# A change to a kernel

A Trainium2 kernel in Tile. Each change is traced through the code before it is run; then its result is given, and at the end why.

## The inputs

From the reference program:

~~~python
D_MODEL = 1024
BATCH = 1
SEQ = 1024
DEPTH = 1
DEC_BATCH = 8
DEC_SEQ = 1
PAST_LEN = 2048
PAGE_SIZE = 128
HEAD_DIM = 64
ATTN_PATTERNS = ((128, 1), (512, 4), (2048, 16))
N_PATTERNS = len(ATTN_PATTERNS)
ATTN_HG = 8
WIN_KEYS = 128
ATTN_QKV = N_PATTERNS * 3 * ATTN_HG * HEAD_DIM
ATTN_OUT = ATTN_HG * HEAD_DIM
ROPE_THETA = 10000.0
ATTN_SCALE = HEAD_DIM ** -0.5
NEG_INF = -1e30
SSD_INNER = D_MODEL
SSD_HEADDIM = 64
SSD_HEADS = SSD_INNER // SSD_HEADDIM
SSD_GROUPS = 2
SSD_HPG = SSD_HEADS // SSD_GROUPS
SSD_STATE = 128
SSD_CONV = 4
SSD_CONV_DIM = SSD_INNER + 2 * SSD_GROUPS * SSD_STATE
SSD_CHUNK = 128
MIX_IN = ATTN_QKV + SSD_INNER + SSD_CONV_DIM + SSD_HEADS
MIX_OUT = ATTN_OUT + SSD_INNER
FFN_HIDDEN = -(-8 * D_MODEL // (3 * 256)) * 256
NORM_EPS = 1e-6
kernel_name = 'hymba_ssd_dilated_swa_decoder_step'
_first_inputs = setup_inputs
_narrow_inputs = setup_inputs
~~~

The reference program's inputs, by name, type and shape:

~~~text
x_prompt: float32 [1, 1024, 1024]
x_sample: float32 [8, 1, 1024]
cache_kv_w128: float32 [1, 8, 128, 2, 8, 64]
cache_kv_w512: float32 [1, 8, 512, 2, 8, 64]
cache_kv_w2048: float32 [1, 8, 2048, 2, 8, 64]
state_conv: float32 [1, 8, 3, 1536]
state_ssm: float32 [1, 8, 16, 64, 128]
norm_mix_pre: float32 [1, 1024]
norm_mix_post: float32 [1, 1024]
norm_ffn_pre: float32 [1, 1024]
norm_ffn_post: float32 [1, 1024]
w_in: float32 [1, 1024, 7184]
w_out: float32 [1, 1536, 1024]
conv_w: float32 [1, 4, 1536]
conv_b: float32 [1, 1536]
dt_bias: float32 [1, 16]
a_log: float32 [1, 16]
d_skip: float32 [1, 16]
ssd_norm_w: float32 [1, 1024]
w_ffn_in: float32 [1, 1024, 5632]
w_ffn_out: float32 [1, 2816, 1024]
~~~

## The kernel

This version passes the check below. Parts that the changes do not touch are left out, as marked.

~~~python
from contextlib import ExitStack, contextmanager
import numpy as np
import concourse.bass as bass
import concourse.tile as tile
from concourse import mybir
F32 = mybir.dt.float32
F32R = mybir.dt.float32r
AF = mybir.ActivationFunctionType
ALU = mybir.AluOpType
AX = mybir.AxisListType
PSUM = bass.MemoryType.PSUM
DRAM = bass.MemoryType.DRAM
P = 128
D = 1024
S = 1024
NB = 8
T = S + NB
KT = D // P
CW = T // 3
CH = [(i * CW, (i + 1) * CW) for i in range(3)]
CL = [(0, 388), (388, 776), (776, T)]
LW = 388
GAP = ((1, 1, 3), (1, 1, 4), (2, 4, 8))
HID = 2816
HT = HID // P
NG = 3
WIN = (128, 512, 2048)
DIL = (1, 4, 16)
PKW = tuple(min(w, S) for w in WIN)
HP = 4
PAST = 2048
EPS = 1e-6
HB = T // 4
CACHE = ((4, 0), (4, 1), (4, 2), (5, 0), (5, 2), (6, 1), (7, 0), (7, 2))
RATE = (0.35, 0.43)
NEG = -1e30
SCALE = 0.125
PC_NORM = 0
PC_CW = PC_NORM + 5 * 8
PC_CB = PC_CW + 48
PC_DS = PC_CB + 12
PC_N = PC_DS + 8
MIX_PRE, MIX_POST, FFN_PRE, FFN_POST, SSD_NORM = range(5)
def trunk(tc, a, o):
# ... lines 45 to 47 left out
    def prio(kind):
        old, tc.cur_priority = tc.cur_priority, ctr[kind]
        yield
        ctr[kind], tc.cur_priority = tc.cur_priority, old
    es = ExitStack()
    def pool(stack, name, bufs=1, space=None, side=None):
        kw = {}
        if space is not None:
            kw["space"] = space
        if side is not None:
            kw["side"] = side
        return stack.enter_context(tc.tile_pool(name=name, bufs=bufs, **kw))
    const = pool(es, "const", side="left")
    rowp = pool(es, "row", 2, side="left")
    actp = pool(es, "act", 16, side="left")
# ... lines 63 to 68 left out
    pst = pool(es, "pst", 1, PSUM)
    psn = pool(es, "psn", 1, PSUM)
    dram = pool(es, "dram", 1, DRAM)
    def dtile(name, shape):
        return dram.tile(shape, F32, name=name)
    def side_ps(name="sp"):
        return pss.tile([P, 512], F32, tag="sp", name=name)
    def att_ps(name="ap"):
        p = {"sps": psa, "nps": psn}.get(name, pst)
        return p.tile([P, 512], F32, tag="ap", name=name)
# ... lines 79 to 96 left out
    def after(ins, first):
        tc.add_manual_dep(ins.ins, first.ins.name,
                          mybir.DependencyInfo(mybir.DependencyClass.Sync, mybir.DependencyReason.DATA),
                          reason="order")
    def behind(ins, prev):
        tc.add_manual_dep(ins.ins, prev.ins.name,
                          mybir.DependencyInfo(mybir.DependencyClass.NoSync, mybir.DependencyReason.DATA),
                          reason="order")
    def next_copy(ins):
        pace[1] += pace[0]
        if copies and pace[1] >= 1:
            pace[1] -= 1
            d, s = copies.pop()
            after(nc.sync.dma_start(out=d, in_=s), ins)
    ident = const.tile([P, P], F32, name="ident")
    ones = const.tile([P, P], F32, name="ones")
    par = const.tile([P, PC_N], F32, name="par")
    dat = const.tile([P, HP * NB], F32, name="dat")
    epst = const.tile([P, 1], F32, name="epst")
    def nw(which, k):
        c = PC_NORM + which * 8 + k
        return par[:, c:c + 1]
    nload = [0]
    def load_w(src, cols, share=False, kind="w"):
        with prio(kind):
            wr = wrp.tile([P, 1024], F32, tag="wr", name="wr")
            wh = whp.tile([P, 1024], F32R, tag="wh", name="wh")
            wl = wlp.tile([P, 1024], F32R, tag="wl", name="wl")
            nc.sync.dma_start(out=wr[:, :cols], in_=src)
            nload[0] += 1
            if nload[0] == 1:
                for q in range(4):
                    qs = slice(q * 256, (q + 1) * 256)
                    nc.gpsimd.tensor_scalar(out=wh[:, qs], in0=wr[:, qs], scalar1=1.0, scalar2=0.0, op0=ALU.mult,
                                            op1=ALU.add)
                    nc.gpsimd.tensor_tensor(out=wl[:, qs], in0=wr[:, qs], in1=wh[:, qs], op=ALU.subtract)
            elif share == 2:
                nc.scalar.copy(wh[:, :cols], wr[:, :cols])
                nc.gpsimd.tensor_tensor(out=wl[:, :cols], in0=wr[:, :cols], in1=wh[:, :cols], op=ALU.subtract)
            elif share and nload[0] % 2:
                nc.scalar.copy(wh[:, :cols], wr[:, :cols])
                nc.vector.tensor_tensor(out=wl[:, :cols], in0=wr[:, :cols], in1=wh[:, :cols], op=ALU.subtract)
            else:
                nc.scalar.copy(wh[:, :cols], wr[:, :cols])
                nc.vector.tensor_tensor(out=wl[:, :cols], in0=wr[:, :cols], in1=wh[:, :cols], op=ALU.subtract)
        return wh, wl
    def unit(ps, w, hs, ls, c, ch=CH):
        wh, wl = w
        c0, c1 = ch[c]
        n = len(hs)
        with prio("main"):
            for k in range(n):
                ws = slice(k * P, (k + 1) * P)
                for j, (x, y) in enumerate(((wh, hs[k]), (wl, hs[k]), (wh, ls[k]))):
                    last = nc.tensor.matmul(ps, x[:, ws], y[:, c0:c1], start=(k == 0 and j == 0),
                                            stop=(k == n - 1 and j == 2))
        return last
    gpools = [psg]
    ngp = [0]
    def gps(name="g", cw=CW):
        q = gpools[ngp[0] % len(gpools)]
        ngp[0] += 1
        if q is psg:
            return q.tile([P, 512], F32, tag="g", name=name)[:, :cw]
        return q.tile([P, 512], F32, tag="sp" if q is pss else "ap", name=name)[:, :cw]
    def gemm(src, cols, hs, ls, evac, cc=(0, 1, 2), share=False, ends=None):
        w = load_w(src, cols, share)
        for c in cc:
            ps = gps()
            last = unit(ps, w, hs, ls, c)
            if ends:
                ends[0][ends[1], c] = last
            with prio("evac"):
                next_copy(evac(c, ps))
        return last
    def rms(src_ps, dst):
        nc.scalar.activation(out=dst, in_=src_ps, func=AF.Sqrt, bias=epst, scale=1.0 / D)
        nc.vector.reciprocal(dst, dst)
# ... lines 175 to 181 left out
    xh = [actp.tile([P, T], F32R, tag="act", name=f"xh{k}") for k in range(KT)]
    xl = [actp.tile([P, T], F32R, tag="act", name=f"xl{k}") for k in range(KT)]
    with ExitStack() as ps0:
        xp = pool(ps0, "xp", 3, side="left")
        sp = pool(ps0, "sqp", 3, side="left")
        for c, (c0, c1) in enumerate(CH):
            xc = xp.tile([P, KT, CW], F32, tag="xc", name="xc")
            with prio("evac"):
                ssq = side_ps("ssq")
                for k in range(KT):
                    nc.sync.dma_start(out=xc[:, k], in_=a["xT"][k, :, c0:c1])
                    sq = sp.tile([P, CW], F32, tag="sq", name="sq")
                    nc.scalar.activation(out=sq, in_=xc[:, k], func=AF.Square)
                    nc.tensor.matmul(ssq[:, :CW], ones, sq, start=(k == 0), stop=(k == KT - 1))
                r = sp.tile([P, CW], F32, tag="r", name="r")
# ... lines 197 to 206 left out
    def scaled(dst, ps, c, r):
        c0, c1 = CH[c]
        return nc.vector.tensor_tensor(out=dst, in0=ps, in1=r[:dst.shape[0], c0:c1], op=ALU.mult)
# ... lines 210 to 233 left out
    cos = rc.tile([P, T], F32, name="cos")
    sin = rc.tile([P, T], F32, name="sin")
    mask = ac.tile([P, 2 * P], F32, name="mask")
    mask2 = ac.tile([P, P], F32, name="mask2")
    dec = [const.tile([P, NG, HP, NB], F32, name=f"dec{i}") for i in range(3)]
    mx = ac.tile([P, NG, 8, 8], F32, name="mx")
    ngm = ac.tile([P, NG, 8, 8], F32, name="ngm")
    den = ac.tile([P, NG, 8, 8], F32, name="den")
# ... lines 242 to 251 left out
    tri = sc.tile([P, P], F32, name="tri")
    dtb = sc.tile([P, 144], F32, name="dtb")
    alog = sc.tile([P, 144], F32, name="alog")
    wdt = rawp.tile([P, KT, 16], F32, tag="raw", name="wdt")
    wdth = sc.tile([P, KT, 32], F32R, name="wdth")
    cst = sc.tile([P, 12, NB, 3], F32, name="cst")
    xd = sc.tile([P, 12, NB], F32, name="xd")
    cd_ = sc.tile([P, 12, NB], F32, name="cdc")
    ct_ = sc.tile([P, 12, NB], F32, name="ctc")
    pcv = sc.tile([P, 12, 3], F32, name="pcv")
# ... lines 262 to 267 left out
    def cw(m, j):
        c = PC_CW + m * 4 + j
        return par[:, c:c + 1]
    for m in range(12):
        xb = swpp.tile([P, 3 + T], F32, tag="swp", name="xb")
        with prio("evac"):
            nc.gpsimd.memset(xb[:, 0:3], 0.0)
        def ev(c, ps, xb=xb):
            c0, c1 = CH[c]
            return nc.scalar.copy(xb[:, 3 + c0:3 + c1], ps)
# ... lines 278 to 290 left out
        with prio("side"):
            cv = rawp.tile([P, T], F32, tag="raw", name="cv")
# ... lines 293 to 307 left out
        def bc8(x):
            return x.unsqueeze(2).to_broadcast([P, 12, NB])
# ... lines 310 to 321 left out
    dtT = rawp.tile([32, T], F32, tag="raw", name="dtT")
    for c, (c0, c1) in enumerate(CH):
        ps = gps("dps")
# ... lines 325 to 336 left out
    def small(name, n=144):
        return sc.tile([P, n], F32, name=name)
    with prio("side"):
# ... lines 340 to 373 left out
        cst_sb = csp.tile([16, 8, P], F32, tag="e", name="cst_sb")
# ... lines 375 to 383 left out
        for i, src in ((0, dt), (1, s1)):
            dex = csp.tile([NB, 16, 64], F32, tag="e", name="dex")
# ... lines 386 to 390 left out
        ddt = sc.tile([P, 2, KT, NB], F32, name="ddt")
        nc.vector.tensor_copy(ddt.rearrange("p i k b -> p (i k b)"), dtp[:, :P])
        dtx = sc.tile([P, KT, NB], F32, name="dtx")
# ... lines 394 to 396 left out
        bcr = sc.tile([32, P], F32, name="bcr")
        nc.vector.tensor_copy(bcr, btp[:32, :P])
        nc.sync.dma_start(out=bcr_d, in_=bcr)
        yd = sc.tile([P, KT, NB], F32, name="yd")
    def ssm_decode(g, hf):
        bs = slice(hf * 4, hf * 4 + 4)
        bcb = []
        for j in (g, 2 + g):
            t = xgp.tile([P, 4, P], F32, tag="xg", name="bd")
# ... lines 406 to 410 left out
        for k in range(g * 4, g * 4 + 4):
            hs = sdp.tile([P, 4, P], F32, tag="xdt", name="hs")
            tm = sdp.tile([P, 4, P], F32, tag="xdd", name="tm", bufs=1)
# ... lines 414 to 422 left out
    hst = sc.tile([P, 2, 512], F32, name="hst")
    def ssd(c, g):
        ts = slice(c * P, (c + 1) * P)
        hc = slice(c * 16 + g * 8, c * 16 + g * 8 + 8)
        def b64(x):
            return x[:, hc].unsqueeze(2).to_broadcast([P, 8, 64])
        def v64(x):
            return x.rearrange("p (h x) -> p h x", h=8)
        xg = xgp.tile([P, 4, P], F32, tag="xg", name="xg")
        nc.sync.dma_start(out=xg, in_=xs_d[g * 4:g * 4 + 4, :, ts].rearrange("q p t -> p q t"))
        bg = xgp.tile([P, 2, P], F32, tag="bg", name="bg")
        nc.sync.dma_start(out=bg, in_=bc_d.rearrange("(i g) p t -> g p i t", g=2)[g][:, :, ts])
        e = csp.tile([P, 8, P], F32, tag="e", name="e")
# ... lines 436 to 441 left out
        xdt = sdp.tile([P, 512], F32, tag="xdt", name="xdt")
        xdd = sdp.tile([P, 512], F32, tag="xdd", name="xdd", bufs=1)
# ... lines 444 to 448 left out
        gm = sdp.tile([P, P], F32, tag="gm", name="gm")
        bt = sdp.tile([P, P], F32, tag="bt", name="bt")
        nc.vector.tensor_tensor(out=gm, in0=gb[:, 0:P], in1=tri, op=ALU.mult)
        nc.scalar.copy(bt, gb[:, P:2 * P])
        if c:
            eb = sdp.tile([P, 4, P], F32, tag="eb", name="eb")
# ... lines 455 to 487 left out
    with prio("side"):
# ... lines 489 to 494 left out
        t8 = sc.tile([P, KT, NB], F32, name="t8")
# ... lines 496 to 500 left out
    def perm(x, g, j):
        if g == 0:
            return x[:, j * P:(j + 1) * P]
        if g == 1:
            r, m = j // 2, j % 2
            return x[:, 0:S].rearrange("p (i r) -> p r i", r=4)[:, r, m * P:(m + 1) * P]
        return x[:, j * P:(j + 1) * P]
    def porder(x, g):
        d = DIL[g]
        if d == 1:
            return x[:, 0:S]
        return x[:, 0:S].rearrange("p (i r) -> p r i", r=d)
    def pview(x, g):
        d = DIL[g]
        if d == 1:
            return x[:, 0:S]
        return x[:, 0:S].rearrange("p (r i) -> p r i", r=d)
    def proj_raw(mt):
        rw = rawp.tile([P, T], F32, tag="raw", name="rw")
        def ev(c, ps, rw=rw):
            c0, c1 = CH[c]
            return nc.scalar.copy(rw[:, c0:c1], ps)
        gemm(a["w_in"][mt], 1024, xh, xl, ev)
        return rw
    def do_v(g, hp):
        rw = proj_raw(g * 12 + 8 + hp)
        with prio("side"):
            nc.sync.dma_start(out=o[f"pv{g}"][hp], in_=rw[:, S - PKW[g]:S])
            nc.vector.tensor_copy(dec[2][:, g, hp], rw[:, S:T])
            vt = vtp.tile([P, 8, P], F32, tag="vt", name="vt")
            if g == 2:
                vp = swpp.tile([P, 3 + T], F32, tag="swp", name="vp")
# ... lines 533 to 541 left out
    def do_qk(g, hp, which):
        rw = proj_raw(g * 12 + 4 * which + hp)
        with prio("side"):
            sw = swpp.tile([P, 3 + T], F32, tag="swp", name="sw")
# ... lines 546 to 551 left out
            qr = qp.tile([P, S], F32, tag="qr", name="qr")
# ... lines 553 to 561 left out
    def attend(g, hp, qr, kr, vt):
        nh = nhp.tile([P, S], F32, tag="nh", name="nh")
        for j in range(8):
# ... lines 565 to 579 left out
            sm = smp.tile([P, 2, 2 * P], F32, tag="sm", name="sm")
# ... lines 581 to 599 left out
            pt = ptp.tile([P, 4, P], F32, tag="pt", name="pt")
# ... lines 601 to 606 left out
                nps = att_ps("nps")
# ... lines 608 to 621 left out
    def pattern(g):
# ... lines 623 to 628 left out
        with prio("side"):
            stt = ac.tile([P, 8, 16], F32, name=f"stt{g}")
# ... lines 631 to 648 left out
    with prio("side"):
        bones = dcp.tile([P, 2], F32, name="bones")
# ... lines 651 to 653 left out
        prod = dcp.tile([P, NG, HP * NB], F32, name="prod")
        sal = dcp.tile([32, 2, NG, 129], F32, name="sal")
    def dec_scores(g):
        nc.vector.tensor_tensor(out=prod[:, g], in0=dec[0][:, g].rearrange("p h b -> p (h b)"),
                                in1=dec[1][:, g].rearrange("p h b -> p (h b)"), op=ALU.mult)
        rows = dcp.tile([NB, 3, 512], F32, tag="rows", name="rows")
# ... lines 660 to 666 left out
        scs = dcp.tile([P, 2, HP, NB], F32, tag="scs", name=f"scs{g}")
        for b in range(NB):
            kt = ckp.tile([P, 512], F32, tag="kv", name="kt")
            nc.sync.dma_start(out=kt, in_=a[f"cache{g}"][b].rearrange("(k r) c -> r k c", r=DIL[g])[0, :, 0:512])
            qb = qbp.tile([P, 512], F32, tag="qb", name="qb")
# ... lines 672 to 689 left out
    with prio("side"):
        dec_scores(2)
        dmx = dcp.tile([32, 2], F32, name="dmx")
        dde = dcp.tile([32, 2], F32, name="dde")
# ... lines 694 to 706 left out
        for g in range(NG):
            pn = dcp.tile([32, 2, 64], F32, name=f"pn{g}")
# ... lines 709 to 715 left out
        dpt = const.tile([P, NG, 2, 32], F32, name="dpt")
        nc.vector.tensor_copy(dpt.rearrange("p g h x -> p (g h x)"), pnp[:, P:P + 192])
        dnv = const.tile([P, NG, HP * NB], F32, name="dnv")
# ... lines 719 to 731 left out
    QT = 256
    cvp = pool(rst, "cvp", 6, side="right")
    ah = cap.tile([P, HP, T], F32R, name="ah")
    al = cap.tile([P, HP, T], F32R, name="al")
    with prio("late"):
        sn = []
        for g in range(NG):
            t = cap.tile([P, 8, 16], F32, name=f"sn{g}")
            nc.sync.dma_start(out=t, in_=st_d[g].rearrange("(n i) f -> i n f", i=P))
            sn.append(t)
        mm = cap.tile([P, 8, 8], F32, name="mm")
        md = cap.tile([P, 8, 8], F32, name="md")
        mt_ = cap.tile([P, 8, 8], F32, name="mt_")
# ... lines 745 to 747 left out
        for g in range(NG):
            t = cap.tile([P, 8, 8], F32, name=f"wg{g}")
            nc.vector.tensor_tensor(out=t, in0=sn[g][:, :, 0:8], in1=mm, op=ALU.subtract)
            nc.scalar.activation(out=t, in_=t, func=AF.Exp, scale=SCALE)
            wg.append(t)
            if g == 0:
                nc.vector.tensor_tensor(out=md, in0=t, in1=sn[g][:, :, 8:16], op=ALU.mult)
# ... lines 755 to 758 left out
        wo = cap.tile([P, NG, 8, 8], F32, name="wo")
        wtp = side_ps("wtp")
        for g in range(NG):
            nc.vector.tensor_tensor(out=wo[:, g].rearrange("p h n -> p n h"), in0=wg[g], in1=md, op=ALU.mult)
            nc.tensor.transpose(wtp[:64, g * P:(g + 1) * P], wo[:, g].rearrange("p h n -> p (h n)"), ident)
        wts = cap.tile([64, NG, P], F32, name="wts")
        nc.scalar.copy(wts.rearrange("r g t -> r (g t)"), wtp[:64, :NG * P])
        nc.sync.dma_start(out=w_d.rearrange("g h (n t) -> (h n) g t", t=P), in_=wts)
        for q in range(S // QT):
            for hp in range(HP):
                qs = slice(q * QT, (q + 1) * QT)
                nt = mgp.tile([P, NG, QT], F32, tag="nt", name="nt")
                nc.sync.dma_start(out=nt, in_=n_d[:, hp, :, qs].rearrange("g p t -> p g t"))
                wt = mgp.tile([P, NG, QT], F32, tag="wt", name="wt")
                for h in range(2):
                    nc.sync.dma_start(out=wt[h * 64:(h + 1) * 64],
                                      in_=w_d[:, 2 * hp + h, qs].unsqueeze(0).to_broadcast([64, NG, QT]))
                nc.gpsimd.tensor_tensor(out=nt, in0=nt, in1=wt, op=ALU.mult)
                nc.vector.tensor_tensor(out=nt[:, 0], in0=nt[:, 0], in1=nt[:, 1], op=ALU.add)
# ... lines 778 to 780 left out
    with prio("side"):
        rt = rowp.tile([P, T], F32, tag="row", name="rt")
        acc = gp.tile([P, T], F32, tag="acc", name="acc", bufs=1)
    yg = []
    zlast, zts = {}, []
    for k in range(KT):
        if k == 4:
            gpools[:] = [psg, pss]
        zt = gp.tile([P, T], F32, tag="zt", name="zt")
        def ev(c, ps, zt=zt):
            c0, c1 = CH[c]
            return nc.scalar.copy(zt[:, c0:c1], ps)
        zts.append(zt)
        gemm(a["w_in"][36 + k], 1024, xh, xl, ev, ends=(zlast, k))
        with prio("side"):
            yt = mixp.tile([P, T], F32, tag="mix", name=f"yg{k}")
            nc.sync.dma_start(out=yt, in_=y_d[k])
        with prio("evac"):
            nc.scalar.activation(out=zt, in_=zt, func=AF.Silu)
            nc.vector.tensor_tensor(out=yt, in0=yt, in1=zt, op=ALU.mult)
            yg.append(yt)
            if k == 0:
                nc.scalar.activation(out=acc, in_=yt, func=AF.Square)
            else:
                nc.scalar.activation(out=zt, in_=yt, func=AF.Square)
                if k < KT - 2:
                    nc.gpsimd.tensor_tensor(out=acc, in0=acc, in1=zt, op=ALU.add)
    with prio("late"):
        sel = cap.tile([P, NB * NB], F32, name="sel")
        nc.vector.memset(sel, 0.0)
        nc.vector.memset(sel[:, 0:NB * NB:NB + 1], 1.0)
        ops = att_ps("nps")
        for b in range(NB):
            vts = []
            for g in range(NG):
                vt = cvp.tile([P, 512], F32, tag="cv", name="cvt")
                nc.sync.dma_start(out=vt, in_=a[f"cache{g}"][b].rearrange("(k r) c -> r k c", r=DIL[g])[0, :, 512:1024])
                pw = dpt[:, g].rearrange("p h (x b) -> p b x h", b=NB)[:, b].unsqueeze(3)
                v4 = vt.rearrange("p (x h d) -> p x h d", x=HP, h=2)
                (nc.gpsimd if g else nc.vector).tensor_tensor(out=v4, in0=v4, in1=pw.to_broadcast([P, HP, 2, 64]),
                                                              op=ALU.mult)
                vts.append(vt)
            nc.vector.tensor_tensor(out=vts[0], in0=vts[0], in1=vts[1], op=ALU.add)
            nc.vector.tensor_tensor(out=vts[0], in0=vts[0], in1=vts[2], op=ALU.add)
            behind(nc.tensor.matmul(ops[:NB], sel[:, b * NB:(b + 1) * NB], vts[0], start=(b == 0), stop=(b == NB - 1)),
                   zlast[CACHE[b]])
        osb = cvp.tile([NB, 512], F32, tag="cv", name="osb")
        nc.scalar.copy(osb, ops[:NB])
        otp = att_ps("nps")
        for hp in range(HP):
            nc.tensor.transpose(otp[:, hp * NB:(hp + 1) * NB], osb[:, hp * P:(hp + 1) * P], ident[:NB, :NB])
# ... lines 832 to 840 left out
    with prio("evac"):
        for k in range(KT):
            sh.append(actp.tile([P, T], F32R, tag="act", name=f"sh{k}"))
            sl.append(actp.tile([P, T], F32R, tag="act", name=f"sl{k}"))
        for cs_ in (slice(0, 2 * CW), slice(2 * CW, T)):
            for k in range(KT):
                hi, lo = sh[k][:, cs_], sl[k][:, cs_]
                nc.scalar.activation(out=hi, in_=yg[k][:, cs_], func=AF.Copy, scale=nw(SSD_NORM, k))
                nc.vector.scalar_tensor_tensor(out=lo, in0=yg[k][:, cs_], scalar=nw(SSD_NORM, k), in1=hi,
                                               op0=ALU.mult, op1=ALU.subtract)
    gpools.append(psa)
    ngp[0] = 0
    mix = [mixp.tile([P, T], F32, tag="mix", name=f"mix{m}") for m in range(KT)]
    def ssm_ev(m):
        return lambda c, ps: scaled(mix[m][:, CH[c][0]:CH[c][1]], ps, c, rt)
    def ssm_w(m, share=False):
        return load_w(a["w_out"][m][:, 512:1536], 1024, share)
    ws = [ssm_w(m) for m in range(2)]
    pq = [[gps() for c in range(2)] for m in range(2)]
    with prio("main"):
        for k in range(KT):
            for m in range(2):
                for j in range(3):
                    for c in range(2):
                        ins = nc.tensor.matmul(pq[m][c], ws[m][j == 1][:, k * P:(k + 1) * P],
                                         (sl if j == 2 else sh)[k][:, CH[c][0]:CH[c][1]],
                                         start=(k == 0 and j == 0), stop=(k == KT - 1 and j == 2))
                        if (k, m, j, c) == (3, 1, 2, 1):
                            middle = ins
    with prio("evac"):
        for c, (c0, c1) in enumerate(CH):
            sp_ = att_ps("ptp")
            behind(nc.tensor.matmul(sp_[:, :CW], ones, acc[:, c0:c1], start=True, stop=False), middle)
            for i in (KT - 2, KT - 1):
                nc.tensor.matmul(sp_[:, :CW], ones, zts[i][:, c0:c1], start=False, stop=(i == KT - 1))
            rms(sp_[:, :CW], rt[:, c0:c1])
    gst.close()
    np_ = pool(mst, "np", 2, side="left")
    with prio("evac"):
        for m in range(2):
# ... lines 881 to 887 left out
    def load_pair(m, keep):
        with prio("w"):
            if keep:
                wh = (rowp.tile([P, T], F32R, tag="row", name=f"wah{m}")[:, :1024] if m
                      else wrs.tile([P, 1024], F32R, name=f"wah{m}"))
                wl = wrs.tile([P, 1024], F32R, name=f"wal{m}")
            else:
                wh = whp.tile([P, 1024], F32R, tag="wh", name="wh")
                wl = wlp.tile([P, 1024], F32R, tag="wl", name="wl")
            wr = wrp.tile([P, 1024], F32, tag="wr", name="wr")
# ... lines 898 to 903 left out
    fh = [actp.tile([P, T], F32R, tag="act", name=f"fh{k}") for k in range(KT)]
    fl = [actp.tile([P, T], F32R, tag="act", name=f"fl{k}") for k in range(KT)]
    silu = []
    def stat(x, first, acc, prev=None):
        if first:
            ins = nc.scalar.activation(out=acc, in_=x, func=AF.Square)
            if prev is not None:
                behind(ins, prev)
        else:
            sq = np_.tile([P, T], F32, tag="fs", name="sq", bufs=2)[:, :CW]
            nc.scalar.activation(out=sq, in_=x, func=AF.Square)
            nc.vector.tensor_tensor(out=acc, in0=acc, in1=sq, op=ALU.add)
    def finish(acc, dst, cw=CW, prev=None):
        sp_ = side_ps("nps")
        ins = nc.tensor.matmul(sp_[:, :cw], ones, acc, start=True, stop=True)
        if prev is not None:
            behind(ins, prev)
        rms(sp_[:, :cw], dst)
    class Norms:
        def __init__(self, c):
            self.c0, self.c1 = CH[c]
            self.acc = np_.tile([P, CW], F32, tag="nacc", name="nacc")
        def part(self, m, ps):
            mv = mix[m][:, self.c0:self.c1]
            r = nc.vector.tensor_tensor(out=mv, in0=mv, in1=ps, op=ALU.add)
            stat(mv, m == 0, self.acc)
            return r
        def first(self, prev):
            c0, c1 = self.c0, self.c1
            with prio("evac"):
                r = np_.tile([P, CW], F32, tag="nr", name="nr", bufs=1)
                finish(self.acc, r, prev=prev)
                self.r = r
        def resid(self, prev):
            c0, c1 = self.c0, self.c1
            with prio("evac"):
                r = self.r
                self.acc = np_.tile([P, CW], F32, tag="nacc", name="nacc2")
                self.h = []
                for i in range(3):
                    n = min(3, KT - 3 * i)
                    x = np_.tile([P, 3, CW], F32, tag="xr", name="xr", bufs=3)
                    nc.sync.dma_start(out=x[:, :n], in_=a["xT"][3 * i:3 * i + n, :, c0:c1].rearrange("k p t -> p k t"))
                    self.h += [x[:, j] for j in range(n)]
                    for m in range(3 * i, 3 * i + n):
                        mv, h = mix[m][:, c0:c1], self.h[m]
                        nc.vector.tensor_tensor(out=mv, in0=mv, in1=r, op=ALU.mult)
                        nc.vector.scalar_tensor_tensor(out=h, in0=mv, scalar=nw(MIX_POST, m), in1=h, op0=ALU.mult,
                                                       op1=ALU.add)
                        stat(h, m == 0, self.acc, silu[-1] if silu and m == 0 else None)
                    nc.sync.dma_start(out=h_d[3 * i:3 * i + n, :, c0:c1].rearrange("k p t -> p k t"), in_=x[:, :n])
        def second(self, prev):
            c0, c1 = self.c0, self.c1
            with prio("evac"):
                r = np_.tile([P, CW], F32, tag="nr", name="nr2", bufs=1)
                finish(self.acc, r, prev=prev)
                for m in range(KT):
                    mv = mix[m][:, c0:c1]
                    nc.vector.scalar_tensor_tensor(out=mv, in0=self.h[m], scalar=nw(FFN_PRE, m), in1=r, op0=ALU.mult,
                                                   op1=ALU.mult)
                    nc.scalar.copy(fh[m][:, c0:c1], mv)
                    self.end = nc.vector.tensor_tensor(out=fl[m][:, c0:c1], in0=mv, in1=fh[m][:, c0:c1], op=ALU.subtract)
    ahead = []
    def step(last, n=1):
        ahead[:] = [(k - n, f) for k, f in ahead]
        while ahead and ahead[0][0] <= 0:
            ahead.pop(0)[1](last)
    def att_part(c):
        nm = Norms(c)
        for m in range(KT):
            if m % 2 == 0:
                pair = kept[m] if m in kept else load_pair(m, False)
            ps = gps()
            last = unit(ps, [x[:, (m % 2) * 512:(m % 2 + 1) * 512] for x in pair], ahs, als, c)
            with prio("evac"):
                nm.part(m, ps)
            step(last, .5)
        ahead.extend(zip(GAP[c], (nm.first, nm.resid, nm.second)))
        return nm
# ... lines 983 to 988 left out
    fst = ExitStack()
    tx = pool(fst, "tx", 12, side="right")
    def far_weights(q):
        with prio("w"):
            wr = wrp.tile([P, 1024], F32, tag="wr", name="wr")
            wh = tx.tile([P, T], F32R, tag="tx", name="wxh")[:, :1024]
            wl = tx.tile([P, T], F32R, tag="tx", name="wxl")[:, :1024]
            nc.sync.dma_start(out=wr, in_=a["w_fin"][q])
            nc.scalar.copy(wh, wr)
            nc.vector.tensor_tensor(out=wl, in0=wr, in1=wh, op=ALU.subtract)
        return wh, wl
    def plain(t, c, w):
        c0, c1 = CH[c]
        pg = gps("pg")
        unit(pg, w[0], fh, fl, c)
        pu = gps("pu")
        last = unit(pu, w[1], fh, fl, c)
        with prio("evac"):
            s = np_.tile([P, T], F32, tag="fs", name="fs", bufs=2)[:, :CW]
            silu.append(nc.scalar.activation(out=s, in_=pg, func=AF.Silu))
            next_copy(nc.vector.tensor_tensor(out=s, in0=s, in1=pu, op=ALU.mult))
            nc.sync.dma_start(out=hid_d[t][:, c0:c1], in_=s)
        step(last, 2)
    half = {}
    def x_raw(s):
        a0 = 2 * s * HB
        A, B = slice(a0, a0 + HB), slice(a0 + HB, a0 + 2 * HB)
        half[s, "b11"] = [(fh[k][:, A], fl[k][:, A]) for k in range(4)]
        half[s, "b21"] = [(fh[4 + k][:, A], fl[4 + k][:, A]) for k in range(4)]
        half[s, "b22"] = [(fh[4 + k][:, B], fl[4 + k][:, B]) for k in range(4)]
    def x_sums(s):
        a0 = 2 * s * HB
        A, B = slice(a0, a0 + HB), slice(a0 + HB, a0 + 2 * HB)
        def split(name, ks, cols):
            hi = tx.tile([P, T], F32R, tag="tx", name=f"x{name}h").rearrange("p (k t) -> p k t", k=4)
            lo = tx.tile([P, T], F32R, tag="tx", name=f"x{name}l").rearrange("p (k t) -> p k t", k=4)
            for k in range(4):
                x = mix[ks + k][:, cols]
                nc.scalar.copy(hi[:, k], x)
                nc.vector.tensor_tensor(out=lo[:, k], in0=x, in1=hi[:, k], op=ALU.subtract)
            half[s, name] = [(hi[:, k], lo[:, k]) for k in range(4)]
# ... lines 1030 to 1039 left out
    def x_last(s):
        a0 = 2 * s * HB
        A, B = slice(a0, a0 + HB), slice(a0 + HB, a0 + 2 * HB)
        with prio("evac"):
            for k in range(4):
                nc.scalar.copy(fh[k][:, B], mix[k][:, A])
                nc.vector.tensor_tensor(out=fl[k][:, B], in0=mix[k][:, A], in1=fh[k][:, B], op=ALU.subtract)
        half[s, "t1"] = [(fh[k][:, B], fl[k][:, B]) for k in range(4)]
# ... lines 1048 to 1051 left out
    def w_blocks(t):
        res = {}
        with prio("w"):
            g = wrp.tile([P, 1024], F32, tag="wr", name="wg")
            nc.sync.dma_start(out=g, in_=a["w_fin"][t])
            u = wrp.tile([P, 1024], F32, tag="wr", name="wu")
            nc.sync.dma_start(out=u, in_=a["w_fin"][HT + t])
            sa = rowp.tile([P, T], F32, tag="row", name="sa")
            sb = rowp.tile([P, T], F32, tag="row", name="sb")
            a11, a12, a21, a22 = g[:, :512], g[:, 512:], u[:, :512], u[:, 512:]
            s1, s2, s3, s4 = sa[:, :512], sa[:, 512:1024], sb[:, :512], sb[:, 512:1024]
            def slot():
                p, tag = wslots[nws[0] % len(wslots)]
                nws[0] += 1
                return p.tile([P, 1024 if p in (whp, wlp) else T], F32R, tag=tag, name="wsl")
            def split(n0, n1, x):
                wh, wl = slot(), slot()
                nc.scalar.copy(wh[:, :1024], x)
                nc.vector.tensor_tensor(out=wl[:, :1024], in0=x, in1=wh[:, :1024], op=ALU.subtract)
                res[n0] = (wh[:, :512], wl[:, :512])
                res[n1] = (wh[:, 512:1024], wl[:, 512:1024])
            def sub(dst, x, y):
                nc.vector.tensor_tensor(out=dst, in0=x, in1=y, op=ALU.subtract)
# ... lines 1075 to 1083 left out
            nc.vector.tensor_tensor(out=w[:, 512:1024], in0=a22, in1=w[:, :512], op=ALU.subtract)
            res["t4"] = (w[:, :512], w[:, 512:1024])
        return res
    def blocks(t, s, w):
        def prod(name):
            q, tag = banks[nbk[0] % 8]
            nbk[0] += 1
            ps = q.tile([P, 512], F32, tag=tag, name="fb")[:, :HB]
            wh, wl = w[name]
            with prio("main"):
                for k, (hi, lo) in enumerate(half[s, name]):
                    ks = slice(k * P, (k + 1) * P)
                    for j, (x, y) in enumerate(((wh, hi), (wl, hi), (wh, lo))):
                        nc.tensor.matmul(ps, x[:, ks], y, start=(k == 0 and j == 0), stop=(k == 3 and j == 2))
            return ps
        def add(dst, x, y):
            return nc.vector.tensor_tensor(out=dst, in0=x, in1=y, op=ALU.add)
        p = np_.tile([P, 4, HB], F32, tag="xr", name="fp", bufs=3)
        o_ = np_.tile([P, 4, HB], F32, tag="fs", name="fo", bufs=2)
# ... lines 1103 to 1124 left out
        with prio("evac"):
            next_copy(add(up[:, 0], u3, b))
            nc.scalar.activation(out=gate, in_=gate, func=AF.Silu)
            nc.vector.tensor_tensor(out=up, in0=up, in1=gate, op=ALU.mult)
            nc.sync.dma_start(out=hid_d[t][:, 2 * s * HB:(2 * s + 2) * HB], in_=up.rearrange("p i t -> p (i t)"))
    groups = [(0, 6), (6, 12), (12, 18), (18, 22)]
    hid = {}
    hslots = [(tx, "tx")] * 12 + [(actp, "act")] * 16
    nhs = [0]
    def hid_load(t):
        with prio("w"):
            hr = (rowp.tile([P, T], F32, tag="row", name="hr") if t < 2
                  else np_.tile([P, T], F32, tag="xr", name="hr", bufs=3))
            nc.sync.dma_start(out=hr, in_=hid_d[t])
            res = []
            for i in range(2):
                p, tag = hslots[nhs[0] % 28]
                nhs[0] += 1
                res.append(p.tile([P, T], F32R, tag=tag, name=f"h{'hl'[i]}{t}"))
            nc.scalar.copy(res[0], hr)
            nc.vector.tensor_tensor(out=res[1], in0=hr, in1=res[0], op=ALU.subtract)
        hid[t] = res
    def ffn_out(gi):
        t0, t1 = groups[gi]
# ... lines 1149 to 1151 left out
        if gi < len(groups) - 1:
            for m in range(KT):
                def ev(c, ps, m=m):
                    c0, c1 = CH[c]
                    if gi == 0:
                        return nc.scalar.copy(fac[m][:, c0:c1], ps)
                    return nc.vector.tensor_tensor(out=fac[m][:, c0:c1], in0=fac[m][:, c0:c1], in1=ps, op=ALU.add)
                gemm(a["w_fout"][m][:, t0 * P:t1 * P], n, hs, ls, ev)
            return
        res = []
        for m in range(KT):
            with prio("w"):
                if m % 2 == 0:
                    wr = wrp.tile([P, 1024], F32, tag="wr", name="wr")
                    nc.sync.dma_start(out=wr.rearrange("p (m x) -> p m x", m=2),
                                      in_=a["w_fout"][m:m + 2, :, t0 * P:t1 * P].rearrange("m p x -> p m x"))
                wt = actp.tile([P, T], F32R, tag="act", name=f"ow{m}")
                wh, wl, src = wt[:, 0:n], wt[:, n:2 * n], wr[:, m % 2 * n:(m % 2 + 1) * n]
                nc.scalar.copy(wh, src)
                nc.gpsimd.tensor_tensor(out=wl, in0=src, in1=wh, op=ALU.subtract)
            res.append((wh, wl))
        hres = []
        with prio("side"):
            for m in range(KT):
                h = tx.tile([P, T], F32, tag="tx", name=f"hres{m}")
                nc.sync.dma_start(out=h, in_=h_d[m])
                hres.append(h)
        acct = np_.tile([P, T], F32, tag="xr", name="facc", bufs=3)
        accs = [acct[:, c0:c1] for c0, c1 in CL]
        summed = [None]
        def ev(m, c, ps):
            c0, c1 = CL[c]
            fv, acc = fac[m][:, c0:c1], accs[c][:, :c1 - c0]
            r = nc.vector.tensor_tensor(out=fv, in0=fv, in1=ps, op=ALU.add)
            if m == 0:
                nc.scalar.activation(out=acc, in_=fv, func=AF.Square)
            else:
                sq = np_.tile([P, T], F32, tag="fs", name="fsq", bufs=2)
                nc.scalar.activation(out=sq[:, :c1 - c0], in_=fv, func=AF.Square)
                summed[0] = nc.vector.tensor_tensor(out=acc, in0=acc, in1=sq[:, :c1 - c0], op=ALU.add)
            nc.scalar.activation(out=fv, in_=fv, func=AF.Copy, scale=nw(FFN_POST, m))
            return r
        def out_unit(m, c, w):
            ps = gps(cw=CL[c][1] - CL[c][0])
            last = unit(ps, w, hs, ls, c, CL)
            with prio("evac"):
                next_copy(ev(m, c, ps))
            return last
        def put(c, m, r, prev=None):
            c0, c1 = CL[c]
            fv = fac[m][:, c0:c1]
            ins = nc.vector.tensor_tensor(out=fv, in0=fv, in1=r, op=ALU.mult)
            if prev is not None:
                behind(ins, prev)
            if c < 2:
                nc.vector.tensor_tensor(out=fv, in0=fv, in1=hres[m][:, c0:c1], op=ALU.add)
                nc.sync.dma_start(out=o["yT"][m, :, c0:c1], in_=fv)
                return
            n = c1 - c0
            two = fac[m - m % 2][:, 0:2 * n].rearrange("p (i t) -> p i t", i=2)
            nc.vector.tensor_tensor(out=two[:, m % 2], in0=fv, in1=hres[m][:, c0:c1], op=ALU.add)
            if m % 2:
                nc.sync.dma_start(out=o["yT"][m - 1:m + 1, :, c0:c1].rearrange("k p t -> p k t"), in_=two)
        r = None
        for c, (c0, c1) in enumerate(CL):
            for m in range(KT):
                last = out_unit(m, c, res[m])
                if c and m == 1:
                    with prio("evac"):
                        p0, p1 = CL[c - 1]
                        r = rowp.tile([P, T], F32, tag="row", name="fr")[:, :p1 - p0]
                        finish(accs[c - 1][:, :p1 - p0], r, p1 - p0, prev=last)
                if c and m > 1:
                    with prio("evac"):
                        for i in ((m - 2,) if m < KT - 1 else (m - 2, m - 1, m)):
                            put(c - 1, i, r, summed[0])
        with prio("evac"):
            r = rowp.tile([P, T], F32, tag="row", name="fr")[:, :c1 - c0]
            finish(accs[c][:, :c1 - c0], r, c1 - c0)
            for m in range(KT):
                put(c, m, r)
# ... lines 1233 to 1236 left out
    for t in range(3):
        for c in range(2):
            plain(t, c, pw[t])
    assert not ahead
    for s in range(2):
        x_raw(s)
# ... lines 1243 to 1256 left out
    fac = [mixp.tile([P, T], F32, tag="mix", name=f"fac{m}") for m in range(KT)]
    for gi, (t0, t1) in enumerate(groups):
        for t in range(t0, t1):
            hid_load(t)
# ... lines 1261 to 1284 left out
def laid_out(inp):
# ... lines 1286 to 1295 left out
    cols = [f[n][0].reshape(KT, P).T for n in
            ("norm_mix_pre", "norm_mix_post", "norm_ffn_pre", "norm_ffn_post", "ssd_norm_w")]
    cols.append(f["conv_w"][0].reshape(4, 12, P).transpose(2, 1, 0).reshape(P, 48))
    cols.append(f["conv_b"][0].reshape(12, P).T)
    cols.append(np.repeat(f["d_skip"][0], 64).reshape(KT, P).T)
    r["par"] = np.concatenate(cols, axis=1)
    r["dtb"] = np.broadcast_to(np.tile(f["dt_bias"][0], 9)[None], (P, 144))
    r["alog"] = np.broadcast_to(np.tile(f["a_log"][0], 9)[None], (P, 144))
# ... lines 1304 to 1309 left out
OUTS = {"yT": (KT, P, T), "pconv": (P, 12, 3), "sconv": (P, 12, NB, 3), "pssm": (P, 1024), "sssm": (NB, 1024, P)}
# ... lines 1311 to 1314 left out
def outputs(r):
    y = r["yT"].reshape(D, T).T
    res = [np.ascontiguousarray(y[:S]).reshape(1, S, D), np.ascontiguousarray(y[S:]).reshape(NB, 1, D)]
    for g in range(NG):
        w = PKW[g]
# ... lines 1320 to 1323 left out
        kv = np.stack([k.T.reshape(w, 8, 64), v.T.reshape(w, 8, 64)], axis=1)
        res.append(np.ascontiguousarray(kv)[None, None])
    res.append(np.ascontiguousarray(r["pconv"].transpose(2, 1, 0)).reshape(1, 1, 3, 1536))
    res.append(np.ascontiguousarray(r["pssm"].T).reshape(1, 1, 16, 64, P))
    for g in range(NG):
        res.append(r[f"skv{g}"].reshape(1, NB, WIN[g], 2, 8, 64))
    res.append(np.ascontiguousarray(r["sconv"].transpose(2, 3, 1, 0)).reshape(1, NB, 3, 1536))
    res.append(r["sssm"].reshape(1, NB, 16, 64, P))
    return tuple(res)
def kernel(**inputs):
    import concourse.bacc as _bacc
    from concourse.bass_utils import run_bass_kernel_spmd as _run
    arrays = laid_out(inputs)
    nc = _bacc.Bacc("TRN2", target_bir_lowering=False, num_devices=1)
    a = {k: nc.dram_tensor(f"in_{k}", v.shape, F32, kind="ExternalInput").ap() for k, v in arrays.items()}
    o = {k: nc.dram_tensor(f"out_{k}", s, F32, kind="ExternalOutput").ap() for k, s in OUTS.items()}
    with tile.TileContext(nc, schedule_with_timeline_sim=True) as tc:
        trunk(tc, a, o)
    r = _run(nc, [{f"in_{k}": v for k, v in arrays.items()}], core_ids=[0])
    return outputs({k: r.results[0][f"out_{k}"] for k in OUTS})
~~~

## The check

Each version is built for the chip and then run in the instruction-level simulator with its race detector on. The run must end, and the outputs must be finite and agree with the reference within bounds. A version can fail by a data race, a semaphore race, a deadlock, NaN or inf, wrong values, a read of memory that it has not written, or a refusal by the build. The simulator fills memory that was never written with NaN and refuses most reads of bytes that still belong to an earlier tile. Tile gives a tile its slot at its first write; tiles of one tag take their slots in the order in which the code first writes them, while other ready work may be reordered; a deadlock over slots is found when the kernel is built.

## Change 1, to the kernel above

~~~diff
--- before.py
+++ after.py
@@ -1178,12 +1178,26 @@
                 hres.append(h)
         acct = np_.tile([P, T], F32, tag="xr", name="facc", bufs=3)
         accs = [acct[:, c0:c1] for c0, c1 in CL]
+        def np2(i):
+            return tx.tile([P, T], F32, tag="tx", name=f"two{i}")[:, 0:2 * n2].rearrange("p (i t) -> p i t", i=2)
         summed = [None]
+        sums = []
+        n2 = CL[2][1] - CL[2][0]
+        two = [np2(i) for i in range(4)]
+        hsq = []
         def ev(m, c, ps):
             c0, c1 = CL[c]
             fv, acc = fac[m][:, c0:c1], accs[c][:, :c1 - c0]
-            r = nc.vector.tensor_tensor(out=fv, in0=fv, in1=ps, op=ALU.add)
-            if m == 0:
+            if c == 2:
+                fv = two[m // 2][:, m % 2]
+            r = nc.vector.tensor_tensor(out=fv, in0=fac[m][:, c0:c1], in1=ps, op=ALU.add)
+            if c == 2 and m >= KT // 2:
+                if not hsq:
+                    hsq.append(np_.tile([P, T], F32, tag="fs", name="hsq", bufs=2))
+                sq = hsq[0][:, m % 4 * n2:(m % 4 + 1) * n2]
+                nc.scalar.activation(out=sq, in_=fv, func=AF.Square)
+                sums.append(sq)
+            elif m == 0:
                 nc.scalar.activation(out=acc, in_=fv, func=AF.Square)
             else:
                 sq = np_.tile([P, T], F32, tag="fs", name="fsq", bufs=2)
@@ -1203,19 +1217,20 @@
             ins = nc.vector.tensor_tensor(out=fv, in0=fv, in1=r, op=ALU.mult)
             if prev is not None:
                 behind(ins, prev)
-            if c < 2:
-                nc.vector.tensor_tensor(out=fv, in0=fv, in1=hres[m][:, c0:c1], op=ALU.add)
-                nc.sync.dma_start(out=o["yT"][m, :, c0:c1], in_=fv)
-                return
-            n = c1 - c0
-            two = fac[m - m % 2][:, 0:2 * n].rearrange("p (i t) -> p i t", i=2)
-            nc.vector.tensor_tensor(out=two[:, m % 2], in0=fv, in1=hres[m][:, c0:c1], op=ALU.add)
-            if m % 2:
-                nc.sync.dma_start(out=o["yT"][m - 1:m + 1, :, c0:c1].rearrange("k p t -> p k t"), in_=two)
+            nc.vector.tensor_tensor(out=fv, in0=fv, in1=hres[m][:, c0:c1], op=ALU.add)
+            nc.sync.dma_start(out=o["yT"][m, :, c0:c1], in_=fv)
+        def put2(i, r):
+            c0, c1 = CL[2]
+            t = two[i]
+            nc.vector.tensor_tensor(out=t, in0=t, in1=r.unsqueeze(1).to_broadcast([P, 2, n2]), op=ALU.mult)
+            for j in range(2):
+                nc.vector.tensor_tensor(out=t[:, j], in0=t[:, j], in1=hres[2 * i + j][:, c0:c1], op=ALU.add)
+            nc.sync.dma_start(out=o["yT"][2 * i:2 * i + 2, :, c0:c1].rearrange("k p t -> p k t"), in_=t)
         r = None
+        lasts = {}
         for c, (c0, c1) in enumerate(CL):
             for m in range(KT):
-                last = out_unit(m, c, res[m])
+                last = lasts[m] = out_unit(m, c, res[m])
                 if c and m == 1:
                     with prio("evac"):
                         p0, p1 = CL[c - 1]
@@ -1226,10 +1241,15 @@
                         for i in ((m - 2,) if m < KT - 1 else (m - 2, m - 1, m)):
                             put(c - 1, i, r, summed[0])
         with prio("evac"):
-            r = rowp.tile([P, T], F32, tag="row", name="fr")[:, :c1 - c0]
-            finish(accs[c][:, :c1 - c0], r, c1 - c0)
-            for m in range(KT):
-                put(c, m, r)
+            r = rowp.tile([P, T], F32, tag="row", name="fr")[:, :n2]
+            sp_ = side_ps("nps")
+            parts = [(accs[c][:, :n2], lasts[5]), (sums[0], lasts[6]), (sums[1], lasts[6]), (sums[2], lasts[7]),
+                     (sums[3], lasts[7])]
+            for i, (x, prev) in enumerate(parts):
+                behind(nc.tensor.matmul(sp_[:, :n2], ones, x, start=(i == 0), stop=(i == 4)), prev)
+            rms(sp_[:, :n2], r)
+            for i in range(4):
+                put2(i, r)
     pace[0] = RATE[1]
     gpools.extend((pst, psn))
     pw = [(load_w(a["w_fin"][0], 1024), load_w(a["w_fin"][HT], 1024))]
~~~

### Trace

1. The hunks, in diff order.
- Hunk 1a: `np2` makes four tiles `two0..3`, each `[P, T]` F32, pool `tx`, tag "tx" (12 slots), viewed as `[P, 2, 256]`.
- Hunk 1b: `ev` at c == 2 writes `two[m // 2][:, m % 2]` in place of `fac[m][:, 776:1032]`. For m >= 4 the squares go to 256-column slices of one `hsq` tile (pool `np_`, tag "fs", 2 slots) and are listed in `sums`.
- Hunk 2: `put` keeps only its c < 2 form. `put2` multiplies a pair by `r`, adds `hres` and stores. `lasts` is added.
- Hunk 3: `finish` for c == 2 becomes five accumulating matmuls into one "nps" bank of `pss`, each queued behind a named unit, then `rms` and four `put2`.

2. Shapes. `CL[2]` is (776, 1032), so `n2` = 256. `np2` reads `n2` only when called, and `n2 = ...` precedes `two = [...]`. A pair needs 2 * 256 = 512 of 1032 columns. `hsq` slices start at 0, 256, 512 and 768 and end at 1024, inside 1032. `r.unsqueeze(1).to_broadcast([P, 2, n2])` matches `t`. All new elementwise operands are F32 in SBUF, except the PSUM input of the add, which VectorE may read, and the PSUM input of `rms`. Shapes close.

3. Statistics. Rows m = 0..3 go to `accs[2]`: m = 0 takes the branch `elif m == 0`, m = 1..3 the `else`. Rows 4..7 go to `sums[0..3]`. The five matmuls cover `accs[2]` and the four sums with `start=(i == 0)` and `stop=(i == 4)`, so all eight squares are summed once. The square is taken before `AF.Copy, scale=nw(FFN_POST, m)`, so scaling does not enter the norm. `put2` then does times `r` plus `hres`. The arithmetic is the intended one.

4. Who owns tag "tx" when `two[0]` is first written? `hid_load` uses `hslots[nhs[0] % 28]`, twelve `tx` entries then sixteen `act`, two tiles per t.
- t = 0..5: indices 0..11, `tx`.
- t = 6..13: 12..27, `act`.
- t = 14..19: 28..39, `tx` again, filling all twelve slots.
- t = 20, 21: 40..43, `act`.
The last group is (18, 22). Its t = 18 and 19 are indices 36..39, modulo 28 giving 8..11: four `tx` tiles. Its other four tiles are in `act`.

5. Next in tag order are `hres0..7`, written by DMA. They can take the eight slots of t = 14..17, whose readers are the gemms of group (12, 18). Eight `hres` plus four hidden-state tiles make 12, the bound in `pool(fst, "tx", 12, side="right")`. Each `hres[m]` is read at c = 2 only in `put2`, after everything else. So when `two[0]` is due, no `tx` slot is free.

6. What frees one? `out_unit` calls `unit(ps, w, hs, ls, c, CL)` for every c and m, and `unit` loops over all of `hs`, `ls`. The line that builds `hs` is among those left out, but `n = len(hs)` blocks of the group's `t1 - t0` = 4 rows are what `w_fout[..., t0*P:t1*P]` multiplies, so t = 18 and 19 are among them. Their last read is in the unit c = 2, m = 7. Hence the first write of `two[0]`, the add in `ev(0, 2, ps)`, must wait for matmuls of unit (m = 7, c = 2).

7. Does that wait close into a cycle? That add is also the only reader of the PSUM tile of unit (0, 2). Until m = 7 has run, no c = 2 tile is evacuated: `two[1..3]` come later in tag order, and the m = 1 add writes `two[0]` itself. So units m = 0..7 all need their PSUM tiles at once. That is eight tiles of one bank each, and the Trainium skill gives PSUM eight banks per partition. It can work only if the rotation hands each pool exactly as many tiles as it has slots.

8. The rotation. `gpools` is `[psg, pss]`, then `psa` is appended with `ngp[0] = 0`, then `gpools.extend((pst, psn))` makes five. `pst` and `psn` have one slot each. Eight successive calls over five pools give three consecutive pools two tiles. The one phase that doubles neither `pst` nor `psn` starts m = 0 at `psg`: doubled are `psg`, `pss`, `psa`. Any other phase doubles `pst` or `psn` (starting at `pss` doubles `pst`; at `psa`, both).

9. The phase, as far as the text shows. From the reset: `pq` 4; the rest of the eight `w_out` rows over three column chunks, 24 in all with `pq`; `att_part` 3 * 8 = 24, giving 48; six printed `plain` calls, 12, giving 60. Columns 688.. of t = 0..2 are produced in lines left out: 6 more calls if by `plain`, 0 if by `blocks`, which uses `banks`. Then three groups of 8 * 3 = 72, and 16 units of c = 0, 1. Totals are 154 or 148, modulo 5 being 4 or 3. The first starts m = 0 at `psn`, the second at `pst`. A reset of `ngp` in an omitted line would change this, so the phase is likely, not certain.

10. Following both. Start at `psn`: m = 0 psn, 1 psg, 2 pss, 3 psa, 4 pst, 5 psn. Start at `pst`: m = 0 pst, 1 psn, 2 psg, 3 pss, 4 psa, 5 pst. In each, unit m = 5 needs the single bank of unit m = 0. That bank is freed by the add of `ev(0, 2)`, which waits for a `tx` slot, which waits for the last reads of the hidden tiles, those of unit m = 5 among them. In the first case m = 5..7 take psn, psg, pss; even if m = 7 obtained a bank early, the slot needs the hidden tiles' last reader in every unit, m = 5 included. The hidden tiles are read by m = 5 too, so ev0 waits for m = 5 directly. That closes the cycle without m = 7.

11. Could another order break it? Reordering cannot give `two[0]` a slot before `hres`, since `hres` is first written earlier in the code, and even then `two` needs four slots among 12 with 16 live tiles wanted. The demand is 4 hidden + 8 `hres` + 4 `two` = 16 against 12.

12. Remaining places. `hsq` is the tag "fs"; earlier `fsq` tiles end at their adds, so a slot frees. The final `fr` is the third in tag "row" of two; the `fr` for c = 0 is done by then. The `behind` edges on `lasts[5..7]` point from later matmuls to earlier units, and no unit waits for those matmuls, so they add no cycle.

13. Forecast. The arithmetic is sound, but `two` asks for four `tx` slots while eight `hres` and the four tiles of t = 18 and 19 are live until the c = 2 units end. Those units cannot all run without evacuation into `two`, on the rotation the printed calls give. The build should report a deadlock over slots. Only the one phase starting at `psg` would escape it.

Verdict before the run: it deadlocks (chance of passing: 13 in 100).

### Result

The version deadlocked.

~~~text
DeadlockException: Deadlock detected!
Tile two0_17894 (needed by I-18230, InstTensorTensor from kernel.py::1193) is waiting for a slot of tag 'tx' of pool 'tx' (bufs=12); all of that tag's slots are held by hh18_17823, hh19_17829, hl18_17824, hl19_17830, hres0_17877, hres1_17879, hres2_17881, hres3_17883, hres4_17885, hres5_17887, hres6_17889, hres7_17891.
Tile g_18300 (needed by I-18301, InstMatmult from kernel.py::151) is waiting for a slot of tag 'ap' of pool 'pst' (bufs=1); all of that tag's slots are held by g_18217.
Tile g_18320 (needed by I-18321, InstMatmult from kernel.py::151) is waiting for a slot of tag 'ap' of pool 'psn' (bufs=1); all of that tag's slots are held by g_18234.
If the tiles on a line above must be live at the same time, raise bufs= for their tag or give some of them another tag.
  line 1360, in kernel: with tile.TileContext(nc, schedule_with_timeline_sim=True) as tc:
~~~

## Trying a fix

Step 11 found this fault: `two0` waits for tag `tx` (bufs=12), held by `hh18`, `hl18`, `hh19`, `hl19` and `hres0` to `hres7`. The repair needs four slots elsewhere. Tag `act` has 16 and needs twelve: four hidden tiles of t = 20 and 21 plus `ow0` to `ow7`.

~~~diff
--- before.py
+++ after.py
@@ -1180,5 +1180,5 @@
         accs = [acct[:, c0:c1] for c0, c1 in CL]
         def np2(i):
-            return tx.tile([P, T], F32, tag="tx", name=f"two{i}")[:, 0:2 * n2].rearrange("p (i t) -> p i t", i=2)
+            return actp.tile([P, T], F32, tag="act", name=f"two{i}")[:, 0:2 * n2].rearrange("p (i t) -> p i t", i=2)
         summed = [None]
         sums = []
~~~

With the four `two` tiles, `act` holds exactly its 16, since the tiles of t = 6 to 13 end with group (12, 18) at the latest. The adds then evacuate PSUM without waiting for hidden tiles, and the `pst` and `psn` waits end. The count has no spare slot, so a left-out `act` tile that is live then could break it. A fault hidden in the five-matmul sum is the other risk; both seem small. Chance of passing: 91 in 100.

The patched version passed the check.

The run confirms that the patched version builds and gives right values; it was not run on a chip. The patch cures the fault: `two` no longer waits for readers of the last group, so the c = 2 adds can empty their banks. The adds may still wait for hidden tiles of earlier groups, which had the "act" slots before, but the readers of those tiles need nothing from these adds. No part of the change is given up. Tag "act" is left without a spare slot at that point by the printed count. The five-matmul sum passed only together with the rest and is not proven alone.

## Why change 1 failed

A tile's first write must not find every slot of its tag held by tiles with a reader that waits, directly or through other instructions, for that same write. Here the write is the c = 2 add in `ev`. The hidden tiles end with unit m = 7, the `hres` tiles in `put2` after it, and nothing of c = 2 is evacuated before then, because the m = 1 add writes `two[0]` as well and `two[1]` to `two[3]` come after it in the order of the tag.

The side that closes the cycle differs from the one in steps 8 to 10. The units come back to the single bank of `pst` after four calls, not five, so m = 4 waits behind m = 0 and m = 5 behind m = 1. The instruction numbers bear this out: from the tile of m = 0 to the waiting tile in `pst` there are 83, and the tiles and instructions of m = 0 to 3 take 81 without the paced copies, those of m = 0 to 4 take 101.

Before the change the sum went into `fac`, which stands already and needs no new slot.

On a chip. The build stops while the instructions are being ordered, so no program exists and nothing reaches a chip.

The trace in hindsight. The forecast was right. Steps 4 to 7 decided it. Step 10 found the right kind of cycle, a later unit needing m = 0's single bank, but named the wrong unit: it is m = 4, not m = 5. Steps 8 to 10 are false where they rotate over five pools; a left-out line must have changed `gpools`.

The message puts m = 0 in `pst` and m = 1 in `psn`, but with a rotation of four it confirms neither of step 9's totals modulo 5. Step 6 rested on the left-out line that builds `hs`; the message bears it out. Step 9 rested on left-out calls. The escape at `psg` in steps 8 and 13 is false as well: in a rotation of four, eight units come twice to `pst` and twice to `psn` from any start. The patched version bears out the count: with `two` out of "tx" the same rotation of units builds.

To carry over. When an evacuation is redirected from a standing tile into a new tile of a shared tag, count which tiles hold that tag's slots at the first write. Check also whether their last readers wait, directly or through other instructions, for something that only this write brings, such as the PSUM slot that this evacuation would free.
